# A change to a kernel

A Trainium2 kernel in raw Bass. Each change is traced through the code before it is run; then its result is given, and at the end why.

## The inputs

From the reference program:

~~~python
D_MODEL = 1024
BATCH = 1
SEQ = 256
DEPTH = 2
HEAD_DIM = 64
S5_WIDTH = D_MODEL // 4
S5_GROUP = 16
S5_GROUPS = S5_WIDTH // S5_GROUP
S5_STATE = 64
MOBA_WIDTH = 3 * D_MODEL // 8
MOBA_HEADS = MOBA_WIDTH // HEAD_DIM
GDN_WIDTH = 3 * D_MODEL // 8
GDN_HEADS = GDN_WIDTH // HEAD_DIM
MIX_WIDTH = S5_WIDTH + MOBA_WIDTH + GDN_WIDTH
IN_SIZES = (S5_WIDTH, MOBA_WIDTH, MOBA_WIDTH, MOBA_WIDTH,
            GDN_WIDTH, GDN_WIDTH, GDN_WIDTH, GDN_WIDTH, GDN_HEADS, GDN_HEADS)
IN_COLS = sum(IN_SIZES)
MOBA_BLOCK = 256
MOBA_TOPK = 3
MOBA_QBLOCK = 32
GDN_CHUNK = 64
CONV_WIDTH = 4
D_FF = 7 * D_MODEL // 2
N_EXPERTS = 8
TOP_K = 2
N_DENSE = (DEPTH + 1) // 2
N_MOE = DEPTH // 2
DEEPNORM_ALPHA = (2 * DEPTH) ** 0.25
DEEPNORM_BETA = (8 * DEPTH) ** -0.25
LN_EPS = 1e-5
RMS_EPS = 1e-6
kernel_name = "hymba_s5_moba_gdn_deepnorm_moe"
F32 = jnp.float32
~~~

The reference program's inputs, by name, type and shape:

~~~text
x: float32 [1, 256, 1024]
w_in: float32 [2, 1024, 2956]
w_out: float32 [2, 1024, 1024]
s5_lam_re: float32 [2, 16, 64]
s5_lam_im: float32 [2, 16, 64]
s5_log_dt: float32 [2, 16]
s5_b_re: float32 [2, 16, 64, 16]
s5_b_im: float32 [2, 16, 64, 16]
s5_c_re: float32 [2, 16, 16, 64]
s5_c_im: float32 [2, 16, 16, 64]
s5_d: float32 [2, 16, 16]
s5_glu_w: float32 [2, 256, 256]
s5_glu_b: float32 [2, 256]
gdn_conv_w: float32 [2, 4, 1152]
gdn_a_log: float32 [2, 6]
gdn_dt_bias: float32 [2, 6]
gdn_norm_w: float32 [2, 64]
ln1_g: float32 [2, 1024]
ln1_b: float32 [2, 1024]
ln2_g: float32 [2, 1024]
ln2_b: float32 [2, 1024]
ffn_w_gate: float32 [1, 1024, 3584]
ffn_w_up: float32 [1, 1024, 3584]
ffn_w_down: float32 [1, 3584, 1024]
moe_router: float32 [1, 1024, 8]
moe_w_gate: float32 [1, 8, 1024, 3584]
moe_w_up: float32 [1, 8, 1024, 3584]
moe_w_down: float32 [1, 8, 3584, 1024]
~~~

## The kernel

This version passes the check below. Parts that the changes do not touch are left out, as marked.

~~~python
from contextlib import ExitStack
import numpy as np
import concourse.bass as bass
from concourse import mybir
ALU = mybir.AluOpType
ACT = mybir.ActivationFunctionType
F32 = mybir.dt.float32
F32R = mybir.dt.float32r
I32 = mybir.dt.int32
AX_X = mybir.AxisListType.X
P = 128
D = 1024
T = 256
L = 2
NB = T // P
KT = D // P
S5W, MBW, GDW = 256, 384, 384
HD = 64
NH = 6
CH = 64
NC = T // CH
ST = 8
# ... lines 23 to 26 left out
SCALE = HD ** -0.5
NEG = -1.0e30
# ... lines 29 to 32 left out
WIN = [(0, 512), (512, 512), (1024, 384), (1408, 512), (1920, 512), (2432, 524)]
# ... lines 34 to 38 left out
for _j in range(1, FC):
    SEQ += [(w, _j, p) for w in "GU" for p in range(2)] + [("D", _j - 1, p) for p in range(2)]
SEQ += [("D", FC - 1, p) for p in range(2)]
# ... lines 42 to 51 stand in the diff
    r = np.arange(P)
    a, b = r[:, None], r[None, :]
# ... lines 54 to 71 stand in the diff
    c[:, C_EPS6], c[:, C_EPS5], c[:, C_HPI], c[:, C_ONE] = 1e-6, 1e-5, np.pi / 2, 1.0
    return c
PO, PW = {}, 0
for _n, _w in (("lre", L * ST), ("lim", L * ST), ("ldt", L * ST), ("d", L * 2), ("gb", L * 2), ("conv", L * 36),
               ("alog", L * NH), ("dtb", L * NH), ("nw", L * HD), ("c", L * ST * 32), ("router", KT * NE)):
# ... lines 77 to 94 left out
O_DT, O_U, O_T, O_A, O_MM, O_LA = 0, 1536, 3072, 4608, 6144, 9216
O_SQ, O_RN, O_TG = 4608, 6144, 7680
O_SIG = 12032
O_QKV, O_Z = 0, 2304
O_UT, O_QKM, O_MV, O_CIN, O_Y, O_GW = 3072, 3584, 5120, 5888, 8224, 8736
O_KV, O_KG, O_KD, O_UP, O_WT, O_VP, O_O, O_ST = 3072, 4608, 5376, 6144, 6912, 7680, 8448, 3072
def build(nc, x_in, w_in, w_out, consts, params, s5_b, glu_w, ln, wg, wu, wd, mg, mu, md, out):
    ctx = ExitStack()
    with ctx:
# ... lines 104 to 106 left out
        def sem(name):
            sems[name] = ctx.enter_context(nc.semaphore(name))
            return sems[name]
# ... lines 110 to 115 left out
        cst = sb("cst", CW)
# ... lines 117 to 122 left out
        count_i = sb("count_i", 2, I32)
        pos = sb("pos", 2 * 17)[:, :].rearrange("p (b e) -> p b e", b=2)
        comb = sb("comb", 2 * 17)[:, :].rearrange("p (b e) -> p b e", b=2)
# ... lines 126 to 132 stand in the diff
        def zs(o, n):
            return arena[:, A_ZS + o:A_ZS + o + n]
        def zf(o, n):
            return arena[:, A_ZF + o:A_ZF + o + n]
        cos_t = phase[:, 0:ST * T].rearrange("p (j t) -> p j t", j=ST)
        sin_t = phase[:, ST * T:2 * ST * T].rearrange("p (j t) -> p j t", j=ST)
        b_pad = zs(O_BP, 2048).rearrange("p (j r s) -> p j r s", j=ST, r=2)
        c_pad = zs(O_CP, 2048).rearrange("p (j r f) -> p j r f", j=ST, r=2)
        mt = [zs(O_M + 1024 * i, 1024) for i in range(4)]
        states = [zs(O_S + 2048 * r, 2048).rearrange("p (j t) -> p j t", j=ST) for r in range(2)]
        uT = zf(O_UT, 512).rearrange("p (f t) -> p f t", f=2)
        gw = zf(O_GW, 512).rearrange("p (k n) -> p k n", k=2)
        ys = zf(O_Y, 512).rearrange("p (f t) -> p f t", f=2)
        sig = zs(O_SIG, 512).rearrange("p (f t) -> p f t", f=2)
        qkm = zf(O_QKM, 1536).rearrange("p (t n) -> p t n", t=6)
        mv = zf(O_MV, 768).rearrange("p (b n) -> p b n", b=2)
        sc = score_rows[:, :].rearrange("p (h n) -> p h n", h=NH)
        pT = zs(O_PT, 2304).rearrange("p (h n) -> p h n", h=NH)
        qkv = zf(O_QKV, 2304).rearrange("p (c t) -> p c t", c=9)
        zt = zf(O_Z, 768).rearrange("p (b n) -> p b n", b=2)
        cin = zf(O_CIN, 9 * 259).rearrange("p (c t) -> p c t", c=9)
# ... lines 154 to 168 stand in the diff
        osq = up
        raw = [arena[:, A_RAW + PIECE * i:A_RAW + PIECE * (i + 1)] for i in range(RAWS)]
        hi = [parts(f"hi{i}", A_HI + PIECE * i, PIECE) for i in range(PARTS)]
# ... lines 172 to 180 left out
        pick = parts("pick", A_PK, T)[:, :].rearrange("p (b s) -> p b s", b=2)
        pickT = parts("pickT", A_PK + T, T)
        def sm(a, n):
# ... lines 184 to 190 stand in the diff
        std = sb("std", 4)
        ctmp = sb("ctmp", T)[:, :]
        gbh = sb("gbh", 4)
# ... lines 194 to 217 left out
        m0_ready = sem("m0_ready")
        gate_in, gate_ln, gate_tanh, g_ready, tg_ready = (sem(n) for n in ("gate_in", "gate_ln", "gate_tanh",
                                                                            "g_ready", "tg_ready"))
# ... lines 221 to 227 stand in the diff
        a_psum, a_evac, xy_psum, xy_used = (sem(n) for n in ("a_psum", "a_evac", "xy_psum", "xy_used"))
        up_psum_, up_evac, w_psum, w_evac = (sem(n) for n in ("up_psum", "up_evac", "w_psum", "w_evac"))
        s_zero, ws_psum, qs_psum, vp_ready, su_psum, s_ready, qs_used = (
# ... lines 231 to 252 left out
        class Order:
# ... lines 254 to 258 left out
            def wait(self):
                if self.n:
                    self.eng.wait_ge(self.s, self.n)
            def then(self, ins):
                self(ins)
                self.wait()
        def in_chunk(l, c):
            c0, n = WIN[c]
# ... lines 267 to 283 left out
        def _(sp):
            def load_mixer(l):
                for c in range(8):
# ... lines 287 to 290 left out
                    elif l:
                        sp.wait_ge(piece_used, AT["U", FC - 1, 1] + 1)
# ... lines 293 to 317 left out
            sp.dma_start(ident, consts[:, 0:P]).then_inc(ident_loaded, 16)
# ... lines 319 to 338 left out
        def phase_table(eng, step, l):
# ... lines 340 to 343 left out
            step.wait()
# ... lines 345 to 347 left out
            while k < T:
# ... lines 349 to 354 left out
                step.wait()
                step(tt(cos_t[:, :, k:2 * k], a, b, ALU.subtract))
                step.wait()
                step(tt(a, cos_t[:, :, 0:k], sb_, ALU.mult))
                step(tt(b, sin_t[:, :, 0:k], cb, ALU.mult))
                if 2 * k < T:
# ... lines 361 to 363 left out
                    step.wait()
                    step(tt(nxt[0], t0, t1, ALU.subtract))
                    step(eng.tensor_scalar(nxt[1], nxt[1], 2.0, None, ALU.mult))
                step.wait()
                last = tt(sin_t[:, :, k:2 * k], a, b, ALU.add)
                if 2 * k < T:
                    step(last)
                    step.wait()
# ... lines 372 to 386 left out
        def _(pool):
            step = Order(pool, pool_step)
            pool.dma_start(cst[:, C_REV:CW], consts[:, C_REV:CW]).then_inc(tail_loaded, 16)
            pool.dma_start(par[:, :], params).then_inc(par_loaded, 16)
            pool.wait_ge(slot_loaded[0], 16)
            pool.dma_start(cst[:, P:C_REV], consts[:, P:C_REV]).then_inc(cst_loaded, 16)
            pool.dma_start(b_pad, s5_b[0]).then_inc(b_loaded, 16)
            pool.dma_start(gw, glu_w[0]).then_inc(glu_loaded, 16)
            for l in range(L):
# ... lines 396 to 403 left out
                for c in range(6, 9):
                    pool.wait_ge(proj_evac, 13 * l + 7 + c // 2)
                    for w in range(4):
                        cb = cw[:, c, w:w + 1].to_broadcast([P, T])
                        if w == 0:
                            step.then(pool.tensor_tensor(qkv[:, c, :], cin[:, c, 0:T], cb, ALU.mult))
                            continue
                        step.then(pool.tensor_tensor(ctmp, cin[:, c, w:w + T], cb, ALU.mult))
                        ins = pool.tensor_tensor(qkv[:, c, :], qkv[:, c, :], ctmp, ALU.add)
                        if (c, w) == (8, 3):
                            ins.then_inc(conv_v, 1)
                        else:
                            step.then(ins)
# ... lines 417 to 426 stand in the diff
                for v in range(2, 6):
                    if v == 2:
                        pool.wait_ge(t_psum, 3 * (l + 1))
                        pool.wait_ge(u_ready, 3 * (l + 1))
# ... lines 431 to 437 stand in the diff
                    pool.wait_ge(hi_ready, (0, NP)[l] + r + 1)
                    pool.tensor_tensor(lo[r][:, :], raw[r], hi[r][:, :].bitcast(F32), ALU.subtract).then_inc(lo_ready, 1)
# ... lines 440 to 449 left out
        def _(act):
            af = nc.scalar.activation
            step = Order(act, act_step)
            def high_part(i, r):
# ... lines 454 to 456 left out
                af(hi[r % PARTS][:, :], raw[r % RAWS], ACT.Copy).then_inc(hi_ready, 1)
            def gathered(i):
# ... lines 459 to 461 left out
                else:
                    act.wait_ge(piece_used, at(i, NP, AT["U", FC - 1, 1] + 1))
                af(xg[0][:, :], ps[:, 2:4, :].rearrange("p a n -> p (a n)"), ACT.Copy).then_inc(xg_hi, 1)
            def channel_mixer(i, more):
                nb = blocks_of(i)
                hT = hT_d if i is None else hT_e
                for r in range(NP):
                    w, j, p = SEQ[r]
                    if r == NP - 1 and i is not None:
                        for c in range(2):
# ... lines 472 to 475 left out
                            af(ye[0][:, 512 * c:512 * (c + 1)], ps[:, c, :], ACT.Copy).then_inc(ye_hi, 1)
# ... lines 477 to 486 left out
                    if r in AFTER_H:
# ... lines 488 to 490 left out
                        af(hT[j % 2][0][:, :], src, ACT.Copy).then_inc(ht_hi, 1)
                    if i is not None and r == AT["G", 1, 1]:
                        act.wait_ge(pickt_psum, i + 1)
                        af(pickT[:, :], ps[:, 7, 0:T], ACT.Copy).then_inc(pickt_evac, 1)
                    if i is not None and r == AT["U", FC - 1, 1]:
                        gathered(i)
            for l in range(L):
                n_x = 2 * l
                for q in range(2):
                    act.wait_ge(xt_psum, 4 * n_x + q + 1)
                    af(xT[:, 2 * q:2 * q + 2, :], ps[:, q, :], ACT.Copy).then_inc(xt_act, 1)
                if l == 0:
                    act.wait_ge(par_loaded, 16)
                    af(s5s[:, 0:16], par[:, PO["ldt"]:PO["ldt"] + 16], ACT.Exp).then_inc(s5_step, 1)
                    af(nA, par[:, PO["alog"]:PO["alog"] + 12], ACT.Exp).then_inc(nA_exp, 1)
# ... lines 506 to 529 left out
                for h in range(NH):
                    for b, (c0, n) in enumerate(((0, P), (P, T))):
                        af(sc[:, h, c0:c0 + n], sc[:, h, c0:c0 + n], ACT.Exp, bias=nmax[:, 6 * b + h:6 * b + h + 1],
                           accum_out=rsum[:, 6 * b + h:6 * b + h + 1]).then_inc(sc_exp, 1)
# ... lines 534 to 540 left out
                for c in range(3):
                    if c == 2:
                        act.wait_ge(silu_done, 3 * l + 2)
                        act.wait_ge(states_ready, l + 1)
                        af(sq, qkv[:, 0:6, :], ACT.Square).then_inc(sq_done, 1)
                        for h in range(NH):
                            act.wait_ge(pt_psum, NH * l + h + 1)
                            af(pT[:, h, :], ps[:, (7, 0)[h % 2], 0:384], ACT.Copy).then_inc(pt_evac, 1)
                    act.wait_ge(conv_done, 2 * l + c + 1) if c < 2 else act.wait_ge(conv_v, l + 1)
                    af(qkv[:, 3 * c:3 * c + 3, :], qkv[:, 3 * c:3 * c + 3, :], ACT.Silu).then_inc(silu_done, 1)
# ... lines 551 to 553 left out
                af(l1, l1, ACT.Exp, scale=-1.0).then_inc(gate_ln, 1)
                act.wait_ge(gate_ln, 2 * l + 1)
                af(l1, l1, ACT.Ln, bias=cst[:, C_ONE:C_ONE + 1]).then_inc(gate_ln, 1)
                for q, bank in enumerate((2, 3, 6)):
                    act.wait_ge(nrm_psum, 3 * l + q + 1)
                    af(rn[:, 2 * q:2 * q + 2, :], ps[:, bank, :], ACT.Ln, bias=cst[:, C_EPS6:C_EPS6 + 1])\
                        .then_inc(nrm_ln, 1)
                act.wait_ge(nrm_ln, 3 * (l + 1))
                af(rn, rn, ACT.Exp, scale=-0.5).then_inc(nrm_ready, 1)
                act.wait_ge(proj_evac, 13 * (l + 1))
                af(by_bh(beta), ab[:, :, 6:12].rearrange("p b (j r) -> p b j r", j=3), ACT.Tanh, scale=0.5)\
# ... lines 565 to 567 left out
                for f in range(2):
                    af(sig[:, f, :], ps[:, 7, f * T:(f + 1) * T], ACT.Tanh, bias=gbh[:, 2 * l + f:2 * l + f + 1],
                       scale=0.5).then_inc(glu_sig, 1)
                act.wait_ge(gs_psum, l + 1)
                af(gsum, ps[:, 5, 0:48], ACT.Copy).then_inc(gs_evac, 1)
                act.wait_ge(gs_evac, l + 1)
                af(eg, gsum[:, 0:12], ACT.Exp).then_inc(gs_exp, 1)
# ... lines 575 to 583 stand in the diff
                    af(dst, ps[:, bank, :], ACT.Copy).then_inc(kv_evac, 1)
                for n in range(15):
                    act.wait_ge(a_psum, 15 * l + n + 1)
# ... lines 587 to 596 stand in the diff
                    act.wait_ge(o_ss, NB * l + b + 1)
                    af(ss[:, 6 * b:6 * b + 6], ss[:, 6 * b:6 * b + 6], ACT.Sqrt, bias=cst[:, C_EPS6:C_EPS6 + 1],
                       scale=1.0 / HD).then_inc(o_std, 1)
                def norm(n):
                    for b in range(NB):
                        act.wait_ge(ln_var, NB * n + b + 1)
                        af(std[:, b:b + 1], mvar[:, 1:2], ACT.Sqrt, bias=cst[:, C_EPS5:C_EPS5 + 1])\
# ... lines 604 to 608 left out
                if l == 0:
                    for q in range(4):
                        act.wait_ge(xt_psum, 4 * (n_x + 1) + q + 1)
                        af(xs_x[0][:, 2 * q:2 * q + 2, :], ps[:, (4, 3, 6, 7)[q], :], ACT.Copy).then_inc(xs_hi, 1)
                    channel_mixer(None, False)
                    norm(1)
            for b in range(NB):
                act.wait_ge(x_ready, 2 * NB + b + 1)
                af(xs[0][:, b * D:(b + 1) * D], x[:, b, :], ACT.Copy).then_inc(xs_hi, 1)
                for q in range(4 - 2 * b):
                    act.wait_ge(xt_psum, 12 + 4 * b + q + 1)
                    af(xT[:, 2 * q:2 * q + 2, b * P:(b + 1) * P],
                       ps[:, (4, 3, 6, 7)[q], :].rearrange("p (k t) -> p k t", k=2)[:, :, b * P:(b + 1) * P],
                       ACT.Copy).then_inc(xt_act, 1)
            act.wait_ge(gate_exp_in, 1)
            af(rt[:, 100:102], rt[:, 98:100], ACT.Exp).then_inc(gate_exp, 1)
# ... lines 625 to 636 left out
            for b in range(NB):
                act.wait_ge(ln_var, NB * 3 + b + 1)
                af(std[:, b:b + 1], mvar[:, 1:2], ACT.Sqrt, bias=cst[:, C_EPS5:C_EPS5 + 1]).then_inc(ln_std, 1)
        @block.vector
        def _(dve):
            v_ = nc.vector
            tt, ts, stt = v_.tensor_tensor, v_.tensor_scalar, v_.scalar_tensor_tensor
# ... lines 644 to 646 left out
            def s5_parameters():
# ... lines 648 to 697 left out
                ts(gbh[:, :], par[:, PO["gb"]:PO["gb"] + 4], 0.5, None, ALU.mult).then_inc(glu_bias, 1)
                dve.wait_ge(nA_exp, 1)
                step.then(ts(nA, nA, -1.0, None, ALU.mult))
            def c_padded(l):
                cc = par[:, PO["c"] + 256 * l:PO["c"] + 256 * (l + 1)].rearrange("p (j r f) -> p j r f", j=ST, r=2)
# ... lines 703 to 710 left out
                for half in range(2):
                    rows = slice(64 * half, 64 * half + 64)
# ... lines 713 to 721 left out
                step.wait()
            def s5_scan(l, t):
# ... lines 724 to 735 left out
                step.wait()
# ... lines 737 to 748 left out
                if t:
                    step.wait()
                    turn_forward(v_, step, 1).then_inc(states_ready, 1)
                    dve.wait_ge(states_ready, l + 1)
            def norm(n, banks, sum_of):
                for b in range(NB):
# ... lines 755 to 761 left out
                    step.wait()
# ... lines 763 to 770 left out
                    stt(x[:, b, :], x[:, b, :], rstd, lnrow[:, 1, :], ALU.mult, ALU.add).then_inc(s_done, 1)
# ... lines 772 to 782 left out
            def pick_tokens(i):
                for b in range(NB):
                    where = pos[:, b, i:i + 1] if isinstance(i, int) else pos[:, b, bass.ds(i, 1)]
                    ts(pick[:, b, :], C("iota"), where, None, ALU.is_equal).then_inc(pick_ready, 1)
# ... lines 787 to 790 left out
            def channel_mixer(i, more):
# ... lines 792 to 798 left out
                for r in range(NP):
# ... lines 800 to 807 left out
                    if r == NP - 1 and i is not None:
# ... lines 809 to 813 left out
                        for k, bank in enumerate((2, 3, 7, 6)):
# ... lines 815 to 819 left out
                            stt(xc, ps[:, bank, :], comb[:, b, i:i + 1] if isinstance(i, int) else
                                comb[:, b, bass.ds(i, 1)], xc, ALU.mult, ALU.add).then_inc(sc_added, 1)
# ... lines 822 to 835 left out
            for l in range(L):
# ... lines 837 to 856 left out
                step.wait()
                step(v_.tensor_reduce(nmax[:, 0:6], sc[:, :, 0:P], AX_X, ALU.max))
                step.then(v_.tensor_reduce(nmax[:, 6:12], sc[:, :, P:3 * P], AX_X, ALU.max))
                ts(nmax, nmax, -1.0, None, ALU.mult).then_inc(sc_max, 1)
# ... lines 861 to 881 left out
                step.then(tt(x3, ab[:, :, 0:6], pc("dtb", l, NH).unsqueeze(1).to_broadcast([P, 2, NH]), ALU.add))
                stt(l1, xx, -1.0, xx, ALU.mult, ALU.max).then_inc(gate_in, 1)
                dve.wait_ge(y_psum, l + 1)
                for f in range(2):
                    stt_out = stt(ys[:, f, :], uT[:, f, :], par[:, PO["d"] + 2 * l + f:PO["d"] + 2 * l + f + 1],
                                  ps[:, 3, f * T:(f + 1) * T], ALU.mult, ALU.add)
# ... lines 888 to 892 left out
                step.then(stt(xx, xx, 0.0, l1, ALU.max, ALU.add))
                na = nA[:, NH * l:NH * (l + 1)].unsqueeze(1).to_broadcast([P, 2, NH])
# ... lines 895 to 901 stand in the diff
                v_.tensor_copy(xT[:, 4, :], ps[:, 4, 0:T]).then_inc(pv_evac, 1)
                dve.wait_ge(nrm_ready, l + 1)
                step(stt(qkv[:, 0:3, :], qkv[:, 0:3, :], SCALE, rn[:, 0:3, :], ALU.mult, ALU.mult))
                tt(qkv[:, 3:6, :], qkv[:, 3:6, :], rn[:, 3:6, :], ALU.mult).then_inc(qk_ready, 1)
                dve.wait_ge(gate_tanh, l + 1)
                step(ts(beta, beta, 0.5, 0.5, ALU.mult, ALU.add))
                dve.wait_ge(glu_sig, 2 * (l + 1))
# ... lines 909 to 939 stand in the diff
                step.then(tt(ekl, ekl, beta, ALU.mult))
                for b in range(NB):
                    for dst, by in ((kg, eg), (kd, ekl)):
                        h4 = "p (j r d) -> p j r d"
                        step(tt(dst[:, b, :].rearrange(h4, j=3, r=2), kv[:, 0, b, :].rearrange(h4, j=3, r=2),
                                by_bh(by)[:, b].unsqueeze(3).to_broadcast([P, 3, 2, HD]), ALU.mult))
                step(tt(zt.rearrange("p b (h d) -> p (b h) d", h=NH), zt.rearrange("p b (h d) -> p (b h) d", h=NH),
                        pc("nw", l, HD).unsqueeze(1).to_broadcast([P, 12, HD]), ALU.mult))
                step.wait()
                v_.memset(S, 0.0).then_inc(s_zero, 1)
                for v in range(5):
                    for g in range(3):
                        n = 3 * v + g
# ... lines 953 to 962 stand in the diff
                    v_.tensor_copy(up[:, b, :], ps[:, (2, 5)[b], 0:384]).then_inc(up_evac, 1)
                def mixed(b):
# ... lines 965 to 967 left out
                for n in range(NC):
                    b, c = divmod(n, 2)
                    rows = slice(64 * c, 64 * c + 64)
                    dve.wait_ge(up_evac, NB * (l + 1))
                    dve.wait_ge(ws_psum, NC * l + n + 1)
                    tt(vp[rows, b, :], up[rows, b, :], ps[rows, 3, 0:384], ALU.subtract).then_inc(vp_ready, 1)
                    dve.wait_ge(qs_psum, NC * l + n + 1)
                    for r in range(2 if n < NC - 1 else 0):
                        hr = slice(64 * r, 64 * r + 64)
                        by = eS.rearrange("p (c r j b) -> p c b r j", c=2, r=2, j=3)[hr, c, b, r]
                        step(tt(S[hr, :, hr], S[hr, :, hr], by.unsqueeze(2).to_broadcast([64, 3, HD]), ALU.mult))
                    tt(o[rows, b, :].rearrange("p (j r d) -> p j r d", j=3, r=2),
                       ps[rows, 4, 0:384].rearrange("p (j r d) -> p j r d", j=3, r=2),
                       by_bh(eg)[rows, b].unsqueeze(3).to_broadcast([64, 3, 2, HD]), ALU.mult).then_inc(qs_used, 1)
                    if n < NC - 1:
                        dve.wait_ge(su_psum, (NC - 1) * l + n + 1)
                        step.wait()
# ... lines 985 to 989 left out
                    if c:
                        dve.wait_ge(qs_used, NC * l + n + 1)
                        dve.wait_ge(av_psum, NB * l + b + 1)
                        tt(o[:, b, :], o[:, b, :], ps[:, 7, 0:384], ALU.add).then_inc(o_ready, 1)
# ... lines 994 to 1002 left out
                    v_.tensor_reduce(ss[:, 6 * b:6 * b + 6], osq[:, b, :].rearrange("p (h d) -> p h d", h=NH),
                                     AX_X, ALU.add).then_inc(o_ss, 1)
# ... lines 1005 to 1010 left out
                if l == 0:
                    for q in range(4):
                        dve.wait_ge(xs_hi, q + 1)
                        tt(xs_x[1][:, 2 * q:2 * q + 2, :], ps[:, (4, 3, 6, 7)[q], :].rearrange("p (k t) -> p k t", k=2),
                           xs_x[0][:, 2 * q:2 * q + 2, :].bitcast(F32), ALU.subtract).then_inc(xs_lo, 1)
# ... lines 1016 to 1023 left out
            for b in range(NB):
                dve.wait_ge(xs_hi, 4 + b + 1)
                tt(xs[1][:, b * D:(b + 1) * D], x[:, b, :], xs[0][:, b * D:(b + 1) * D].bitcast(F32),
                   ALU.subtract).then_inc(xs_lo, 1)
# ... lines 1028 to 1046 left out
            tt(dif, m2, m1, ALU.subtract).then_inc(gate_exp_in, 1)
            tt(sel_, oh1, oh2, ALU.add).then_inc(sel_ready, 1)
# ... lines 1049 to 1082 left out
        def _(pe):
            mm, tr = nc.tensor.matmul, nc.tensor.transpose
            def chunk(l, c):
                pe.wait_ge(slot_loaded[c % SLOTS], 16 * (2 * l + c // SLOTS + 1))
            def transpose_x(n, banks, blocks=range(NB)):
                for b in blocks:
                    if n:
                        pe.wait_ge(x_ready, NB * (n - 1) + b + 1)
                    for k in range(KT):
                        c0 = (k % 2) * T + b * P
# ... lines 1093 to 1205 left out
            for l in range(L):
# ... lines 1207 to 1239 left out
                for h in range(NH):
                    bank = (2, 3, 0, 1, 4, 5)[h]
                    j, rows = h // 2, slice(64 * (h % 2), 64 * (h % 2) + 64)
# ... lines 1243 to 1286 left out
                for f in range(2):
                    for k in range(2):
                        ins = mm(ps[:, 7, f * T:(f + 1) * T], gw[:, k, f * P:(f + 1) * P], ys[:, k, :],
# ... lines 1290 to 1292 left out
                for h in range(NH):
                    j, rows = h // 2, slice(64 * (h % 2), 64 * (h % 2) + 64)
                    bank, c0 = ((1, 0), (1, T), (4, 0))[j]
                    vc = slice(h * HD, (h + 1) * HD)
                    mm(ps[rows, bank, c0:c0 + P], mv[:, 0, vc], pT[:, h, 0:P], start=True, stop=True)
                    mm(ps[rows, bank, c0 + P:c0 + T], mv[:, 0, vc], pT[:, h, P:2 * P], start=True, stop=False)
                    ins = mm(ps[rows, bank, c0 + P:c0 + T], mv[:, 1, vc], pT[:, h, 2 * P:3 * P], start=False,
                             stop=True)
                ins.then_inc(pv_psum, 1)
                pe.wait_ge(g_ready, l + 1)
                pe.wait_ge(proj_evac, 13 * (l + 1))
# ... lines 1304 to 1315 stand in the diff
                pe.wait_ge(nrm_ln, 3 * (l + 1))
                for n in range(12):
                    wh, b, j = n // 6, (n // 3) % 2, n % 3
                    ins = tr(ps[:, (4, 5, 2)[n // 4], (n % 4) * P:(n % 4 + 1) * P],
# ... lines 1320 to 1341 stand in the diff
                for v in range(5):
                    pe.wait_ge(m_ready, 5 * l + v + 1)
                    for g in range(3):
                        n = 3 * v + g
                        if v == 0:
                            pe.wait_ge(t_ready, 3 * l + g + 1)
                        else:
                            pe.wait_ge(xy_used, 15 * l + n - 2)
# ... lines 1350 to 1383 stand in the diff
                def project(k, bank_at, first, final):
                    b, c = divmod(bank_at, 2)
                    return mm(ps[:, (0, 1, 2, 5)[bank_at], :], xT[:, k, b * P:(b + 1) * P],
                              wo[k // 4][:, k % 4, 512 * c:512 * (c + 1)], start=first, stop=final)
                for n in range(NC):
                    b, c = divmod(n, 2)
                    rows = slice(64 * c, 64 * c + 64)
                    toks = slice(n * CH, (n + 1) * CH)
                    if n:
                        pe.wait_ge(s_ready, 2 * ((NC - 1) * l + n))
                    for j in range(3):
                        ins = mm(ps[rows, 3, j * P:(j + 1) * P], wT[:, j, toks], S[:, j, :], start=True, stop=True)
# ... lines 1396 to 1398 left out
                    for j in range(3):
                        ins = mm(ps[rows, 4, j * P:(j + 1) * P], qkv[:, j, toks], S[:, j, :], start=True, stop=True)
                    ins.then_inc(qs_psum, 1)
                    pe.wait_ge(vp_ready, NC * l + n + 1)
                    for j in range(3 if n < NC - 1 else 0):
                        ins = mm(ps[:, 6, j * P:(j + 1) * P], kd[rows, b, j * P:(j + 1) * P],
                                 vp[rows, b, j * P:(j + 1) * P], start=True, stop=True)
                        if j == 2:
                            ins.then_inc(su_psum, 1)
                    if c:
                        if b:
# ... lines 1410 to 1417 stand in the diff
                        chunk(l, 7)
                        pe.wait_ge(up_evac, NB * (l + 1))
# ... lines 1420 to 1425 left out
                for b in range(NB):
                    pe.wait_ge(og_ready, NB * l + b + 1)
                    for j in range(3):
                        ins = tr(ps[:, 3 + b, j * P:(j + 1) * P], o[:, b, j * P:(j + 1) * P], ident)
# ... lines 1430 to 1454 left out
            mm(ps[:, 1, 16:24], C("ones"), sel_[:, 8:16], start=False, stop=True).then_inc(pos_psum, 1)
# ... lines 1456 to 1467 left out
def kernel(x, w_in, w_out, s5_lam_re, s5_lam_im, s5_log_dt, s5_b_re, s5_b_im, s5_c_re, s5_c_im, s5_d, s5_glu_w,
# ... lines 1469 to 1480 left out
    for r, (bb, cc) in enumerate(((np.asarray(s5_b_re), np.asarray(s5_c_re)), (np.asarray(s5_b_im), np.asarray(s5_c_im)))):
# ... lines 1482 to 1486 left out
    rows = lambda a: np.broadcast_to(np.asarray(a).reshape(1, -1), (P, np.asarray(a).size))
# ... lines 1488 to 1514 left out
~~~

## The check

Each version is built for the chip and then run in the instruction-level simulator with its race detector on. The run must end, and the outputs must be finite and agree with the reference within bounds. A version can fail by a data race, a semaphore race, a deadlock, NaN or inf, wrong values, a read of memory that it has not written, or a refusal by the build. The simulator fills memory that was never written with NaN and refuses most reads of bytes that still belong to an earlier tile.

## Change 1, to the kernel above

~~~diff
--- before.py
+++ after.py
@@ -42,10 +42,10 @@
 AT = {key: r for r, key in enumerate(SEQ)}
 NP = len(SEQ)
 assert NP % RAWS == 0 and NP % PARTS == 0
-_names = ["ident", "cum", "same", "ch0", "ch1", "ones", "causal", "negu", "lv0", "lv1", "lv2", "lv3", "lv4", "lv5",
-          "before", "iota"]
-CO = {n: 128 * i for i, n in enumerate(_names)}
-C_REV = 128 * len(_names)
+_names = ["ident", "cum", "ncum", "same", "ch0", "ch1", "ones", "causal", "before", "iota"]
+_halves = ["idc", "cumc", "neguc", "lv0", "lv1", "lv2", "lv3", "lv4", "lv5"]
+CO = {n: 128 * i for i, n in enumerate(_names)} | {n: 128 * len(_names) + 64 * i for i, n in enumerate(_halves)}
+C_REV = 128 * len(_names) + 64 * len(_halves)
 C_EPS6, C_EPS5, C_HPI, C_ONE = C_REV + 8, C_REV + 9, C_REV + 10, C_REV + 11
 CW = C_REV + 12
 def constant_table():
@@ -54,18 +54,23 @@
     same = (a // CH) == (b // CH)
     c = np.zeros((P, CW), np.float32)
     def put(name, v):
-        c[:, CO[name]:CO[name] + P] = v
+        n = CH if name in _halves else P
+        c[:, CO[name]:CO[name] + n] = v
     put("ident", a == b)
     put("cum", (a <= b) & same)
+    put("ncum", np.where((a <= b) & same, -1.0, 0.0))
     put("same", same)
     put("ch0", a < CH)
     put("ch1", a >= CH)
     put("ones", 1.0)
     put("causal", np.where(b <= a, 0.0, NEG))
-    put("negu", np.where((a <= b) & same, 0.0, NEG))
+    pos, col = a % CH, r[None, :CH]
+    put("idc", pos == col)
+    put("cumc", pos <= col)
+    put("neguc", np.where(pos <= col, 0.0, NEG))
     for v in range(6):
         s = 1 << v
-        put(f"lv{v}", ((b // s) % 2 == 1) & (a // s == b // s - 1))
+        put(f"lv{v}", ((col // s) % 2 == 1) & (pos // s == col // s - 1))
     put("before", a < b)
     put("iota", np.broadcast_to(b, (P, P)))
     c[:, C_REV:C_REV + NE] = NE - np.arange(NE)
@@ -126,7 +131,7 @@
         rt = sb("rt", 160)
         ps = ctx.enter_context(nc.psum_tensor("ps", [P, 8, 512], F32))
         def C(name, rows=slice(0, P)):
-            return cst[rows, CO[name]:CO[name] + P]
+            return cst[rows, CO[name]:CO[name] + (CH if name in _halves else P)]
         ident = C("ident")
         def slot(s):
             return arena[:, A_SLOTS + s * SLOT:A_SLOTS + (s + 1) * SLOT]
@@ -154,15 +159,20 @@
         sq = zs(O_SQ, 1536).rearrange("p (c t) -> p c t", c=6)
         rn = zs(O_RN, 1536).rearrange("p (c t) -> p c t", c=6)
         def by_pair(o):
-            return zs(o, 1536).rearrange("p (i c) -> p i c", i=12)
+            return zs(o, 12 * CH).rearrange("p (i c) -> p i c", i=12)
+        def kk_col(i):
+            return P * (i % 4 if i < 6 else i % 2 if i < 8 else i - 8)
+        def chunk_rows(c):
+            return slice(CH * c, CH * (c + 1))
         tg, dt_, U, Tm, A = by_pair(O_TG), by_pair(O_DT), by_pair(O_U), by_pair(O_T), by_pair(O_A)
         M = [by_pair(O_MM), by_pair(O_MM + 1536)]
-        LA = zs(O_LA, 3072).rearrange("p (i w c) -> p i w c", i=12, w=2)
+        LA = zs(O_LA, 24 * CH).rearrange("p (i w c) -> p i w c", i=12, w=2)
         kv = zf(O_KV, 1536).rearrange("p (w b n) -> p w b n", w=2, b=2)
         kg = zf(O_KG, 768).rearrange("p (b n) -> p b n", b=2)
         kd = zf(O_KD, 768).rearrange("p (b n) -> p b n", b=2)
         up = zf(O_UP, 768).rearrange("p (b n) -> p b n", b=2)
         wT = zf(O_WT, 768).rearrange("p (j t) -> p j t", j=3)
+        w_by_chunk = zf(O_WT, 768).rearrange("p (g c s) -> p c g s", g=6, c=2)
         vp = zf(O_VP, 768).rearrange("p (b n) -> p b n", b=2)
         o = zf(O_O, 768).rearrange("p (b n) -> p b n", b=2)
         S = zf(O_ST, 384).rearrange("p (j e) -> p j e", j=3)
@@ -184,7 +194,7 @@
             return small[:, a:a + n]
         ab = sm(0, 24).rearrange("p (b c) -> p b c", b=2)
         xx, l1, beta, g_i, gsum = sm(24, 12), sm(36, 12), sm(48, 12), sm(60, 12), sm(72, 48)
-        eg, ekl, eS, ngc, rsum, rinv = sm(120, 12), sm(132, 12), sm(144, 24), sm(168, 12), sm(180, 12), sm(192, 12)
+        eg, ekl, eS, rsum, rinv = sm(120, 12), sm(132, 12), sm(144, 24), sm(180, 12), sm(192, 12)
         nmax, ss = sm(204, 12), sm(216, 12)
         stats, mvar, rstd = sm(228, 12), sm(240, 2), sm(242, 1)
         nA = sm(244, 12)
@@ -221,7 +231,7 @@
         nA_exp = sem("nA_exp")
         gs_psum, gs_evac, gs_dve, gs_exp, kd_ready = (sem(n) for n in ("gs_psum", "gs_evac", "gs_dve", "gs_exp",
                                                                         "kd_ready"))
-        gb_psum, gb_evac, dt_exp = sem("gb_psum"), sem("gb_evac"), sem("dt_exp")
+        gb_psum, dt_exp = sem("gb_psum"), sem("dt_exp")
         kv_psum, kv_evac = sem("kv_psum"), sem("kv_evac")
         kk_psum, la_ready, m_ready = sem("kk_psum"), sem("la_ready"), sem("m_ready")
         u_ready, t_psum, t_ready = sem("u_ready"), sem("t_psum"), sem("t_ready")
@@ -417,10 +427,10 @@
                 pool.wait_ge(pt_psum, NH * (l + 1))
                 pool.dma_start(lnrow, ln[2 * l].partition_broadcast(P)).then_inc(ln_loaded, 16)
                 for g in range(3):
-                    pool.wait_ge(la_ready, 6 * l + 2 * g + 2)
+                    pool.wait_ge(la_ready, 3 * l + g + 1)
                     ij = slice(4 * g, 4 * g + 4)
                     ins = pool.tensor_tensor(M[1][:, ij, :], LA[:, ij, 1, :],
-                                             C("lv1").unsqueeze(1).to_broadcast([P, 4, P]), ALU.mult)
+                                             C("lv1").unsqueeze(1).to_broadcast([P, 4, CH]), ALU.mult)
                     if g < 2:
                         step(ins)
                 ins.then_inc(m_ready, 1)
@@ -431,7 +441,7 @@
                     if v > 2:
                         pool.wait_ge(a_psum, 15 * l + 3 * (v - 2))
                     pool.tensor_tensor(M[v % 2], LA[:, :, 1, :],
-                                       C(f"lv{v}").unsqueeze(1).to_broadcast([P, 12, P]), ALU.mult)\
+                                       C(f"lv{v}").unsqueeze(1).to_broadcast([P, 12, CH]), ALU.mult)\
                         .then_inc(m_ready, 1)
                 pool.wait_ge(av_psum, NB * (l + 1))
                 for r in range(PARTS):
@@ -575,9 +585,10 @@
                 af(eS, gsum[:, 24:48], ACT.Exp).then_inc(gs_exp, 1)
                 act.wait_ge(gs_dve, l + 1)
                 af(ekl, ekl, ACT.Exp).then_inc(gs_exp, 1)
-                act.wait_ge(gb_evac, 3 * (l + 1))
-                for i in range(12):
-                    af(dt_[:, i, :], dt_[:, i, :], ACT.Exp, bias=ngc[:, i:i + 1]).then_inc(dt_exp, 1)
+                for q, bank in enumerate((7, 0)):
+                    act.wait_ge(gb_psum, 2 * l + q + 1)
+                    af(dt_[:, 6 * q:6 * q + 6, :], ps[:, bank, 0:384].rearrange("p (i c) -> p i c", i=6), ACT.Exp)\
+                        .then_inc(dt_exp, 1)
                 for q, bank in enumerate((4, 5, 2)):
                     act.wait_ge(kv_psum, 3 * l + q + 1)
                     dst = zf(O_KV + 512 * q, 512)
@@ -587,10 +598,12 @@
                     g = n % 3
                     if n >= 3:
                         act.wait_ge(xy_psum, 15 * l + n - 2)
-                    af(A[:, 4 * g:4 * g + 4, :], ps[:, (2, 5)[n % 2], :], ACT.Copy).then_inc(a_evac, 1)
-                for q in range(2):
-                    act.wait_ge(w_psum, 2 * l + q + 1)
-                    af(wT[:, 2 * q:2 * q + 2 - q, :], ps[:, q, 0:512 - 256 * q], ACT.Copy).then_inc(w_evac, 1)
+                    af(A[:, 4 * g:4 * g + 4, :], ps[:, (2, 5)[n % 2], 0:256].rearrange("p (i c) -> p i c", i=4), ACT.Copy)\
+                        .then_inc(a_evac, 1)
+                for c in range(2):
+                    act.wait_ge(w_psum, 2 * l + c + 1)
+                    af(w_by_chunk[:, c], ps[:, c, 0:384].rearrange("p (g s) -> p g s", g=6), ACT.Copy)\
+                        .then_inc(w_evac, 1)
                 for b in range(NB):
                     act.wait_ge(o_ready, NB * l + b + 1)
                     af(osq[:, b, :], o[:, b, :], ACT.Square).then_inc(o_sq, 1)
@@ -895,7 +908,7 @@
                 step.then(tt(x3, x3, na, ALU.mult))
                 v_.tensor_copy(by_bh(g_i), xx.rearrange("p (b j r) -> p b j r", b=2, j=3)).then_inc(g_ready, 1)
                 dve.wait_ge(g_ready, l + 1)
-                tt(tg, C("cum").unsqueeze(1).to_broadcast([P, 12, P]), g_i.unsqueeze(2).to_broadcast([P, 12, P]),
+                tt(tg, C("cumc").unsqueeze(1).to_broadcast([P, 12, CH]), g_i.unsqueeze(2).to_broadcast([P, 12, CH]),
                    ALU.mult).then_inc(tg_ready, 1)
                 dve.wait_ge(pv_psum, l + 1)
                 step(v_.tensor_copy(xT[:, 2:4, :], ps[:, 1, :]))
@@ -909,31 +922,30 @@
                 step.then(stt(sig, sig, 1.0, ys, ALU.add, ALU.mult))
                 ts(xT[:, 0:2, :], sig, 0.5, None, ALU.mult).then_inc(mix_ready, 1)
                 dve.wait_ge(gs_evac, l + 1)
-                step(ts(ngc, gsum[:, 0:12], -1.0, None, ALU.mult))
                 tt(ekl, gsum[:, 12:24], gsum[:, 0:12], ALU.subtract).then_inc(gs_dve, 1)
-                for q, bank in enumerate((7, 0, 1)):
-                    dve.wait_ge(gb_psum, 3 * l + q + 1)
-                    tt(dt_[:, 4 * q:4 * q + 4, :], ps[:, bank, :].rearrange("p (i c) -> p i c", i=4),
-                       C("negu").unsqueeze(1).to_broadcast([P, 4, P]), ALU.add).then_inc(gb_evac, 1)
-                idb = ident.unsqueeze(1)
-                dve.wait_ge(dt_exp, 12 * (l + 1))
-                step.then(tt(dt_, dt_, beta.unsqueeze(2).to_broadcast([P, 12, P]), ALU.mult))
-                for q, bank in enumerate((3, 6, 7, 0, 1, 4)):
-                    dve.wait_ge(kk_psum, 6 * l + q + 1)
-                    ij = slice(2 * q, 2 * q + 2)
-                    tt(LA[:, 2 * q:2 * q + 2], ps[:, bank, :].rearrange("p (i w c) -> p i w c", i=2, w=2),
-                       dt_[:, 2 * q:2 * q + 2, :].unsqueeze(2).to_broadcast([P, 2, 2, P]), ALU.mult)\
-                        .then_inc(la_ready, 1)
-                    dve.wait_ge(la_ready, 6 * l + q + 1)
-                    tt(M[0][:, ij, :], LA[:, ij, 1, :], C("lv0").unsqueeze(1).to_broadcast([P, 2, P]), ALU.mult)\
+                idb = C("idc").unsqueeze(1).to_broadcast([P, 4, CH])
+                dve.wait_ge(dt_exp, 2 * (l + 1))
+                step.then(tt(dt_, dt_, beta.unsqueeze(2).to_broadcast([P, 12, CH]), ALU.mult))
+                for g, filled in enumerate((2, 3, 3)):
+                    dve.wait_ge(kk_psum, 3 * l + filled)
+                    ij = slice(4 * g, 4 * g + 4)
+                    for bank, i0, n in (((3, 0, 4),), ((6, 4, 2), (1, 6, 2)), ((7, 8, 4),))[g]:
+                        ins = tt(LA[:, i0:i0 + n], ps[:, bank, 0:P * n].rearrange("p (i w c) -> p i w c", i=n, w=2),
+                                 dt_[:, i0:i0 + n, :].unsqueeze(2).to_broadcast([P, n, 2, CH]), ALU.mult)
+                        if i0 == 4:
+                            step(ins)
+                    ins.then_inc(la_ready, 1)
+                    dve.wait_ge(la_ready, 3 * l + g + 1)
+                    step.wait()
+                    tt(M[0][:, ij, :], LA[:, ij, 1, :], C("lv0").unsqueeze(1).to_broadcast([P, 4, CH]), ALU.mult)\
                         .then_inc(m0_ready, 1)
                 for g in range(3):
                     ij = slice(4 * g, 4 * g + 4)
-                    dve.wait_ge(m0_ready, 6 * l + 2 * g + 2)
-                    tt(U[:, ij, :], idb.to_broadcast([P, 4, P]), M[0][:, ij, :], ALU.subtract).then_inc(u_ready, 1)
+                    dve.wait_ge(m0_ready, 3 * l + g + 1)
+                    tt(U[:, ij, :], idb, M[0][:, ij, :], ALU.subtract).then_inc(u_ready, 1)
                     dve.wait_ge(t_psum, 3 * l + g + 1)
-                    tt(Tm[:, 4 * g:4 * g + 4, :], idb.to_broadcast([P, 4, P]),
-                       ps[:, (0, 1, 3)[g], :].rearrange("p (i c) -> p i c", i=4), ALU.subtract).then_inc(t_ready, 1)
+                    tt(Tm[:, ij, :], idb, ps[:, (0, 6, 3)[g], 0:256].rearrange("p (i c) -> p i c", i=4),
+                       ALU.subtract).then_inc(t_ready, 1)
                 dve.wait_ge(kv_evac, 3 * (l + 1))
                 dve.wait_ge(gs_exp, 3 * (l + 1))
                 step.wait()
@@ -953,10 +965,10 @@
                         i4 = slice(4 * g, 4 * g + 4)
                         dve.wait_ge(xy_psum, 15 * l + n + 1)
                         if v < 4:
-                            step(tt(Tm[:, i4, :], Tm[:, i4, :], ps[:, (0, 1, 3)[g], :]
+                            step(tt(Tm[:, i4, :], Tm[:, i4, :], ps[:, (0, 1, 3)[g], 0:256]
                                     .rearrange("p (i c) -> p i c", i=4), ALU.subtract))
                         step.wait()
-                        tt(U[:, i4, :], U[:, i4, :], ps[:, (4, 6, 7)[g], :].rearrange("p (i c) -> p i c", i=4),
+                        tt(U[:, i4, :], U[:, i4, :], ps[:, (4, 6, 7)[g], 0:256].rearrange("p (i c) -> p i c", i=4),
                            ALU.subtract).then_inc(xy_used, 1)
                 for b in range(NB):
                     dve.wait_ge(up_psum_, NB * l + b + 1)
@@ -1304,12 +1316,16 @@
                 for q, name in enumerate(("cum", "same", "ch0", "ch1")):
                     ins = mm(ps[:, 5, 12 * q:12 * q + 12], C(name), g_i, start=True, stop=True)
                 ins.then_inc(gs_psum, 1)
-                pe.wait_ge(tg_ready, l + 1)
                 pe.wait_ge(glu_sig, 2 * (l + 1))
                 pe.wait_ge(pv_evac, l + 1)
-                for q, bank in enumerate((7, 0, 1)):
-                    mm(ps[:, bank, :], C("ones"), tg[:, 4 * q:4 * q + 4, :], start=True, stop=True)\
-                        .then_inc(gb_psum, 1)
+                for q, bank in enumerate((7, 0)):
+                    decay = ps[:, bank, 0:384].rearrange("p (i c) -> p i c", i=6)
+                    mm(decay, ident, C("neguc").unsqueeze(1).to_broadcast([P, 6, CH]), start=True, stop=False)
+                    mm(decay, C("ncum"), g_i[:, 6 * q:6 * q + 6].unsqueeze(2).to_broadcast([P, 6, CH]), start=False,
+                       stop=False)
+                    if q == 0:
+                        pe.wait_ge(tg_ready, l + 1)
+                    mm(decay, C("same"), tg[:, 6 * q:6 * q + 6, :], start=False, stop=True).then_inc(gb_psum, 1)
                 pe.wait_ge(qk_ready, l + 1)
                 pe.wait_ge(silu_done, 3 * (l + 1))
                 pe.wait_ge(gs_evac, l + 1)
@@ -1320,22 +1336,27 @@
                              qkv[:, 3 + 3 * wh + j, b * P:(b + 1) * P], ident)
                     if n % 4 == 3:
                         ins.then_inc(kv_psum, 1)
-                pe.wait_ge(gb_evac, 3 * (l + 1))
-                for i in range(12):
-                    if i == 10:
-                        pe.wait_ge(kv_evac, 3 * l + 1)
-                    r, j, b = i // 6, i % 6 // 2, i % 2
-                    rows = slice(64 * r, 64 * r + 64)
-                    ins = mm(ps[:, (3, 6, 7, 0, 1, 4)[i // 2], b * T:(b + 1) * T].rearrange("p (w c) -> p w c", w=2),
-                             qkv[rows, 3 + j, b * P:(b + 1) * P], qkv[rows, j:j + 4:3, b * P:(b + 1) * P],
-                             start=True, stop=True)
-                    if b:
+                for jb in range(6):
+                    j, b = divmod(jb, 2)
+                    for r in range(2):
+                        i = 6 * r + jb
+                        rows = slice(64 * r, 64 * r + 64)
+                        for c in range(2):
+                            toks = slice(b * P + c * CH, b * P + (c + 1) * CH)
+                            ins = mm(ps[chunk_rows(c), (3, 6, 1, 7)[(i + 2 * r) // 4], kk_col(i):kk_col(i) + P]
+                                     .rearrange("p (w s) -> p w s", w=2), qkv[rows, 3 + j, toks],
+                                     qkv[rows, j:j + 4:3, toks], start=True, stop=True)
+                    if jb in (1, 3, 5):
                         ins.then_inc(kk_psum, 1)
+                    if jb == 1:
+                        pe.wait_ge(dt_exp, 2 * l + 1)
                 for g in range(3):
-                    pe.wait_ge(m0_ready, 6 * l + 2 * g + 2)
-                    pe.wait_ge(la_ready, 6 * l + (4, 5, 6)[g])
+                    pe.wait_ge(m0_ready, 3 * l + g + 1)
                     for i in range(4):
-                        ins = tr(ps[:, (0, 1, 3)[g], i * P:(i + 1) * P], M[0][:, 4 * g + i, :], ident)
+                        for c in range(2):
+                            rows = chunk_rows(c)
+                            ins = mm(ps[rows, (0, 6, 3)[g], i * CH:(i + 1) * CH], M[0][rows, 4 * g + i, :],
+                                     C("idc", rows), start=True, stop=True)
                     ins.then_inc(t_psum, 1)
                 pe.wait_ge(u_ready, 3 * (l + 1))
                 pe.wait_ge(kv_evac, 3 * (l + 1))
@@ -1350,34 +1371,45 @@
                         if n >= 2:
                             pe.wait_ge(a_evac, 15 * l + n - 1)
                         for i in range(4 * g, 4 * g + 4):
-                            ins = mm(ps[:, (2, 5)[n % 2], (i % 4) * P:(i % 4 + 1) * P], M[(v + 1) % 2][:, i, :],
-                                     Tm[:, i, :], start=True, stop=True)
+                            c0 = (i % 4) * CH
+                            for c in range(2):
+                                rows = chunk_rows(c)
+                                ins = mm(ps[rows, (2, 5)[n % 2], c0:c0 + CH], M[(v + 1) % 2][rows, i, :],
+                                         Tm[rows, i, :], start=True, stop=True)
                         ins.then_inc(a_psum, 1)
                     for g in range(3):
                         n = 3 * v + g
                         pe.wait_ge(a_evac, 15 * l + n + 1)
                         for i in range(4 * g, 4 * g + 4):
-                            c0 = (i % 4) * P
-                            if v < 4:
-                                mm(ps[:, (0, 1, 3)[g], c0:c0 + P], U[:, i, :], A[:, i, :], start=True, stop=True)
-                            ins = mm(ps[:, (4, 6, 7)[g], c0:c0 + P], A[:, i, :], U[:, i, :], start=True, stop=True)
+                            c0 = (i % 4) * CH
+                            for c in range(2 if v < 4 else 0):
+                                rows = chunk_rows(c)
+                                mm(ps[rows, (0, 1, 3)[g], c0:c0 + CH], U[rows, i, :], A[rows, i, :], start=True,
+                                   stop=True)
+                            for c in range(2):
+                                rows = chunk_rows(c)
+                                ins = mm(ps[rows, (4, 6, 7)[g], c0:c0 + CH], A[rows, i, :], U[rows, i, :], start=True,
+                                         stop=True)
                         ins.then_inc(xy_psum, 1)
                 pe.wait_ge(xy_used, 15 * (l + 1))
                 pe.wait_ge(a_evac, 15 * (l + 1))
                 pe.wait_ge(s_zero, l + 1)
-                for j in range(3):
-                    for b in range(NB):
+                for jb in range(6):
+                    j, b = divmod(jb, 2)
+                    for c in range(2):
+                        rows = chunk_rows(c)
                         for r in range(2):
-                            i = 6 * r + 2 * j + b
-                            ins = mm(ps[64 * r:64 * r + 64, j // 2, (j % 2) * T + b * P:(j % 2) * T + (b + 1) * P],
-                                     kg[:, b, (2 * j + r) * HD:(2 * j + r + 1) * HD], U[:, i, :],
+                            ins = mm(ps[64 * r:64 * r + 64, c, jb * CH:(jb + 1) * CH],
+                                     kg[rows, b, (2 * j + r) * HD:(2 * j + r + 1) * HD], U[rows, 6 * r + jb, :],
                                      start=True, stop=True)
                 ins.then_inc(w_psum, 2)
                 for b in range(NB):
                     for h in range(NH):
                         i = 6 * (h % 2) + 2 * (h // 2) + b
-                        ins = mm(ps[:, (2, 5)[b], h * HD:(h + 1) * HD], U[:, i, :],
-                                 kv[:, 1, b, h * HD:(h + 1) * HD], start=True, stop=True)
+                        for c in range(2):
+                            rows = chunk_rows(c)
+                            ins = mm(ps[rows, (2, 5)[b], h * HD:(h + 1) * HD], U[rows, i, :],
+                                     kv[rows, 1, b, h * HD:(h + 1) * HD], start=True, stop=True)
                     ins.then_inc(up_psum_, 1)
                 pe.wait_ge(w_evac, 2 * (l + 1))
                 wo = [slot_tall((6 + c) % SLOTS) for c in range(2)]
@@ -1410,8 +1442,10 @@
                             pe.wait_ge(o_ready, NB * l + 1)
                         for h in range(NH):
                             i = 6 * (h % 2) + 2 * (h // 2) + b
-                            ins = mm(ps[:, 7, h * HD:(h + 1) * HD], LA[:, i, 0, :], vp[:, b, h * HD:(h + 1) * HD],
-                                     start=True, stop=True)
+                            for cc in range(2):
+                                mine = chunk_rows(cc)
+                                ins = mm(ps[mine, 7, h * HD:(h + 1) * HD], LA[mine, i, 0, :],
+                                         vp[mine, b, h * HD:(h + 1) * HD], start=True, stop=True)
                         ins.then_inc(av_psum, 1)
                     if n == 0:
                         chunk(l, 6)
~~~

### Trace

1. Hunks, in order.
- Names: `ident`, `cum`, `ncum` and others stay 128 wide; `idc`, `cumc`, `neguc`, `lv0`–`lv5` become 64 wide. `C_REV` moves to 10·128 + 9·64 = 1856 (was 16·128 = 2048).
- `constant_table`: new values for `ncum`, `idc`, `cumc`, `neguc`, `lv*`.
- `C()`: 64-column views for the halves.
- Views: `tg, dt_, U, Tm, A, M` become [P,12,64]; `LA` becomes [P,12,2,64]; `kk_col`, `chunk_rows` and `w_by_chunk` are new.
- `ngc` and the semaphore `gb_evac` go.
- Pool: `la_ready` count is now 3 per layer; masks are 64 wide.
- ACT: decay exponentials come straight from banks 7 and 0; `a_evac` from 256 columns; `wT` by chunk.
- DVE: `tg`; `LA` from banks 3, 6, 1, 7; `M[0]`, `U` and `Tm` per group of four; updates read 256 columns.
- PE: three accumulating matmuls per decay bank; kk per 64-token chunk; `M[0]` transposed by matmul; power, w, up and av matmuls per chunk.

2. Constants. In either half, `pos = a % CH` runs 0..63, so `idc` is two stacked 64×64 identities and `neguc` is 0 where `pos <= col`. `put` writes 64 columns for the halves. The two DMAs, `consts[:, P:C_REV]` and `consts[:, C_REV:CW]`, use the same new bounds. All bytes of the table are written.

3. Decay. For q=0, bank 7 columns 0:384 get `ident`ᵀ·`neguc` with `start=True`, then `ncum`·`g_i`, then `same`·`tg`. At row p and column c that is mask − gc[p] + gc[c], with gc the in-chunk cumulative sum; the old code reached the same by `negu` and the bias `ngc`. N is 384, within one bank. The first matmul clears the written-bits and the next two add. `g_i` comes under `g_ready`, `tg` under `tg_ready`. For q=1 bank 0 is alike. ACT waits `gb_psum` 2l+1 and 2l+2; increments are 2 per layer. `dt_` is exp of this: 0 where masked. This closes.

4. Removed waits. `gb_evac` ordered PE's kk writes into banks 7, 0 and 1 after the reads of the decay. Now PE waits `dt_exp >= 2l+1` after jb=1. That ACT increment belongs to the read of bank 7, so bank 7 may be written from jb=2 on. Bank 0 is next written by the transposes, after `m0_ready`, which follows DVE's `dt_exp >= 2(l+1)`. Bank 1 was emptied under `pv_evac`. Banks 3 and 6 last held norm results; PE waits `nrm_ln` for both. No unordered access appears.

5. kk destinations. The lines are `i = 6 * r + jb`, `(3, 6, 1, 7)[(i + 2 * r) // 4]` and `kk_col(i)` = `P * (i % 4 if i < 6 else i % 2 if i < 8 else i - 8)`. Does each pair land where DVE reads it? i + 2r = jb + 8r.
- r=0: jb 0..3 give index 0, bank 3, columns 0, 128, 256, 384. jb 4, 5 give index 1, bank 6, columns 0 and 128.
- r=1, jb=0, 1 (i=6, 7): 8//4 and 9//4 = 2, bank 1, columns 0 and 128.
- r=1, jb=2 (i=8): 10//4 = 2, bank 1, column 0.
- r=1, jb=3 (i=9): 11//4 = 2, bank 1, column 128.
- r=1, jb=4, 5 (i=10, 11): 12//4 and 13//4 = 3, bank 7, columns 256 and 384.

6. kk reads. DVE takes `((3, 0, 4),)`, then `((6, 4, 2), (1, 6, 2))`, then `((7, 8, 4),)`. So i=6, 7 come from bank 1 columns 0:256, and i=8..11 from bank 7 columns 0:512. Group 1 waits `kk_psum` 3l+3, that is, after jb=5. By then bank 1 columns 0:256 hold the products of i=8 and 9, which overwrote i=6 and 7 at jb=2 and 3 with `start=True`. Bank 7 columns 0:256 never receive a kk product; they still hold the decay exponents of pairs 0..3 from step 3.

7. Is there some other writer of bank 7 columns 0:256 between the decay and the group 2 read? The diff's PE order is decay, gs/kv transposes into banks 4, 5, 2, kk, then transposes into 0, 6, 3. None writes bank 7. The next write is the xy matmul for g=2, after `u_ready`. So the stale exponents are what `LA[:, 8:10]` multiplies by `dt_`.

8. Finite or not? The read bytes were written in this layer, so no unwritten memory is met. Masked positions hold about −1e30. Columns 0:256 seen as (i, w, c) put pairs 0,1 under i=8 and 2,3 under i=9, each with the same `pos <= col` mask, so −1e30 meets `dt_` = 0 and gives zero. Unmasked positions hold modest gate sums times a factor no greater than about 1. The triangular inverse on 64 positions may grow but stays far inside fp32. The result is finite and then normalised by RMS (`o_ss`, Sqrt).

9. Does the overwrite count as a race? Both writes are PE matmuls in issue order, and the Trainium skill's PSUM page says matmuls complete in program order. Row groups: r=0 and r=1 use different banks at every jb (3 with 1, 6 with 7), so no two row tiles meet in one bank × quadrant at once here. No PSUM collision.

10. Effect. LA[:, 6:8] holds the pairs of i=8, 9: with r=1, head 2j+1, so head 1 gets head 3's k·k and k·q products. Head 3 (i=8, 9) gets gate exponents. Both `LA[:, i, 1, :]` (feeding M, U) and `LA[:, i, 0, :]` (the av matmul) are wrong, for every token chunk, in both layers.

11. Transposes and power loop. `M[0][rows]` by `C("idc", rows)` gives the transpose of each 64-block in rows of the same half. Banks (0, 6, 3): 6 is free once group 1's LA reads end, shown by `m0_ready` 3l+2; 3 likewise. In the loop, the two halves use different rows and quadrants of a bank, so row tiles do not collide. `a_evac`, `xy_psum` and `xy_used` keep 15 per layer.

12. `w` writes bank c, rows 64r, columns jb·64; the contraction rows follow c, so each bank sees one row tile. `w_by_chunk[:, c]` maps g = jb to j·256 + b·128 + c·64, the token order `wT[:, j, toks]` uses. `w_psum` rises by 2 once; ACT waits 2l+1 and 2l+2, both met. The Pool waits `la_ready` 3l+g+1 match three increments per layer. These close; operands start at partition 0 or 64 on legal engines.

13. Weighing. Synchronisation, mask algebra and layouts elsewhere close. The one fault is on every schedule: `(i + 2 * r) // 4` sends i=8, 9 to bank 1 over i=6, 7, while DVE reads them in bank 7, where old decay exponents remain. Two of six gated heads get wrong coefficients, all finite. The forecast is that the run ends with wrong values against the reference; NaN is the lesser possibility.

Verdict before the run: it gives wrong values (chance of passing: 4 in 100).

### Result

The version was refused by the build.

~~~text
AssertionError: Valid range for Sqrt on the Scalar Engine is [0.0, 3.32306998946229e35], got 4.906304e35
~~~

## Trying a fix

Steps 5 to 7 found this fault. The 4.906304e35, past `Sqrt`'s limit 3.32306998946229e35, is likely `ss` overgrown from bank 7's gate exponents in `LA[:, 8:10]`. A repair must send i=8, 9 to bank 7 and leave i=6, 7 in bank 1; `kk_col` already suits that.

~~~diff
--- before.py
+++ after.py
@@ -1344,5 +1344,5 @@
                         for c in range(2):
                             toks = slice(b * P + c * CH, b * P + (c + 1) * CH)
-                            ins = mm(ps[chunk_rows(c), (3, 6, 1, 7)[(i + 2 * r) // 4], kk_col(i):kk_col(i) + P]
+                            ins = mm(ps[chunk_rows(c), (3, 6, 1, 7)[(i + 4 * r) // 4], kk_col(i):kk_col(i) + P]
                                      .rearrange("p (w s) -> p w s", w=2), qkv[rows, 3 + j, toks],
                                      qkv[rows, j:j + 4:3, toks], start=True, stop=True)
~~~

With `4 * r`, i=6, 7 give 10//4 and 11//4, bank 1, and i=8 to 11 give 12//4 to 15//4, bank 7; r=0 is unchanged. Every column read by DVE now has its own product. Bank 7 is first written at jb=2, just after the wait on `dt_exp`, and each bank still sees one row tile. No count or space changes. What remains is a second fault in the many rewritten layouts, hidden by the overflow. Chance of passing: 91 in 100.

The patched version passed the check.

The run confirms that bank choice was the fault behind the refusal, and that no second one fails this check; the patched version was not run on a chip. The patch cures the fault, adds no wait and gives up nothing of the change. The run does not show which `Sqrt` was refused, nor the growth of `ss`, which the try calls likely. One index list shared by writer and reader would be another way to mend it.

## Why change 1 failed

A PSUM product must be written to the bank and columns from which its reader takes it. Before the change both sides used the tuple `(3, 6, 7, 0, 1, 4)`, PE by `i // 2` and DVE by `q`, so they agreed for every pair.

How the misplaced reads could outgrow the range can be sketched from the code. The exponents are log decays, negative where `pos < col`. `LA` holds them multiplied by `dt_`, which here belongs to another head and so need not shrink them, and the loop inverts identity plus the part of that product where `pos < col`. With negative entries the terms of the inverse add up over 64 positions. With entries near −k it can grow like (1+k) to about the 62nd power, which passes 7e17 already for k near 0.95, and `ACT.Square` doubles the power of ten. That size is an estimate.

The build refuses this version, so no program exists and nothing reaches a chip.

The trace in hindsight. Steps 5 to 7 found the cause and step 10 the right two heads, 1 and 3. Step 8 went wrong: "The triangular inverse on 64 positions may grow but stays far inside fp32. The result is finite and then normalised by RMS". No growth was worked out, and the Sqrt inside that normalisation was treated as harmless.

Even a finite value can leave the range that Sqrt accepts, and the square is taken before it. Step 13 therefore named wrong values where a refusal came first. The exact limit stands only in the message.

Step 7 has two slips that do not change its conclusion. The gs matmuls are issued before the decay, and "None writes bank 7" holds only for columns 0:256, since kk writes i = 10 and 11 to columns 256:512. The passing run of the patched version agrees with step 13 that this was the one fault the check could meet.

To carry over. When a change moves matmul outputs between PSUM banks, tabulate writer bank and column against reader bank and column for every index. If stale data then enters a triangular inverse, bound its growth and its square against the range of the next Sqrt before forecasting finite wrong values.
